# A change to a kernel

A Trainium2 kernel in Tile. Each change is traced through the code before it is run; then its result is given, and at the end why.

## The inputs

From the reference program:

~~~python
D_MODEL = 1024
BATCH = 1
SEQ = 512
DEPTH = 1
D_CONV = D_MODEL // 2
CONV_WIDTH = 31
GROUP_DIM = 64
N_HEADS = 8
N_KV_HEADS = 2
HEAD_DIM = 64
D_ATTN = N_HEADS * HEAD_DIM
D_KV = N_KV_HEADS * HEAD_DIM
WINDOW = 128
BLOCK = 128
D_IN = 2 * D_CONV + D_ATTN + 2 * D_KV
N_GROUPS = 4
EXPERTS_PER_GROUP = 8
N_EXPERTS = N_GROUPS * EXPERTS_PER_GROUP
TOP_K = 2
D_EXPERT = D_MODEL // 4
ALPHA = (2.0 * DEPTH) ** 0.25
BETA = (8.0 * DEPTH) ** -0.25
EPS = 1e-5
NEG_INF = -1e30
kernel_name = "hymba_conformer_swa_sink_hmoe_deepnorm_adaln"
_drawn_inputs = setup_inputs
def setup_inputs(seed: int = 0) -> dict:
    key = jax.random.key(seed)
    ks = jax.random.split(key, 32)
    L, D = DEPTH, D_MODEL
    nrm = lambda k, shp, s: jax.random.normal(k, shp, jnp.float32) * s
    col_scale = jnp.concatenate([
        jnp.full((2 * D_CONV,), BETA), jnp.ones((D_ATTN + D_KV,)), jnp.full((D_KV,), BETA)])
    return {
        "x": nrm(ks[0], (BATCH, SEQ, D), 1.0),
        "c": nrm(ks[1], (BATCH, D), 1.0),
        "w_ada": nrm(ks[2], (L, D, 6 * D), 0.5 * D ** -0.5),
        "b_ada": nrm(ks[3], (L, 6 * D), 0.02),
        "w_in": nrm(ks[4], (L, D, D_IN), D ** -0.5) * col_scale,
        "b_in": nrm(ks[5], (L, D_IN), 0.02),
        "conv_w": nrm(ks[6], (L, CONV_WIDTH, D_CONV), CONV_WIDTH ** -0.5),
        "conv_b": nrm(ks[7], (L, D_CONV), 0.02),
        "conv_ln_g": 1.0 + nrm(ks[8], (L, D_CONV), 0.02),
        "conv_ln_b": nrm(ks[9], (L, D_CONV), 0.02),
        "conv_out_g": 1.0 + nrm(ks[10], (L, D_CONV), 0.02),
        "sinks": nrm(ks[11], (L, N_HEADS), 0.5),
        "attn_out_g": 1.0 + nrm(ks[12], (L, D_ATTN), 0.02),
        "w_out": nrm(ks[13], (L, D_CONV + D_ATTN, D), (D_CONV + D_ATTN) ** -0.5 * BETA),
        "b_out": nrm(ks[14], (L, D), 0.02),
        "ln1_g": 1.0 + nrm(ks[15], (L, D), 0.02),
        "ln1_b": nrm(ks[16], (L, D), 0.02),
        "w_router_group": nrm(ks[17], (L, D, N_GROUPS), D ** -0.5),
        "b_router_group": nrm(ks[18], (L, N_GROUPS), 0.01),
        "w_router_expert": nrm(ks[19], (L, D, N_EXPERTS), D ** -0.5),
        "b_router_expert": nrm(ks[20], (L, N_EXPERTS), 0.01),
        "w_gate": nrm(ks[21], (L, N_EXPERTS, D, D_EXPERT), D ** -0.5 * BETA),
        "w_up": nrm(ks[22], (L, N_EXPERTS, D, D_EXPERT), D ** -0.5 * BETA),
        "w_down": nrm(ks[23], (L, N_EXPERTS, D_EXPERT, D), D_EXPERT ** -0.5 * BETA),
        "ln2_g": 1.0 + nrm(ks[24], (L, D), 0.02),
        "ln2_b": nrm(ks[25], (L, D), 0.02),
    }
def setup_inputs(seed=0):
    import zlib
    import numpy as np
    out = dict(_drawn_inputs(seed))
    spreads = {}
    factors = {'b_ada': 4.806,
     'b_in': 5.545,
     'conv_b': 7.882,
     'conv_ln_g': 8.0,
     'conv_ln_b': 8.0,
     'conv_out_g': 8.0,
     'sinks': 8.0,
     'attn_out_g': 8.0,
     'b_out': 8.0,
     'ln1_g': 2.848,
     'ln1_b': 2.85,
     'w_router_group': 4.556,
     'b_router_group': 8.0,
     'w_router_expert': 4.519,
     'b_router_expert': 8.0,
     'w_gate': 4.15,
     'w_up': 3.991,
     'w_down': 4.012,
     'ln2_g': 2.859,
     'ln2_b': 2.806}
    for name, (base, spread) in spreads.items():
        noise = np.random.default_rng([zlib.crc32(name.encode()), seed]).standard_normal(out[name].shape)
        drawn = base * np.exp(spread * noise) if base else spread * noise
        out[name] = __import__('jax').numpy.asarray(drawn.astype(out[name].dtype))
    for name, factor in factors.items():
        out[name] = (out[name] * factor).astype(out[name].dtype)
    return out
~~~

## The kernel

This version passes the check below. Parts that the changes do not touch are left out, as marked.

~~~python
from contextlib import ExitStack
import concourse.bass as bass
import concourse.tile as tile
from concourse import mybir
from concourse.masks import make_identity
from concourse._compat import with_exitstack
F32 = mybir.dt.float32
F32R = mybir.dt.float32r
BF = mybir.dt.bfloat16
I32 = mybir.dt.int32
U32 = mybir.dt.uint32
AF = mybir.ActivationFunctionType
ALU = mybir.AluOpType
ET = mybir.EngineType
AX = mybir.AxisListType
P = 128
SEQ = 512
D = 1024
NB = 4
KD = 8
NE = 32
FE = 256
DC = 512
TAPS = 31
ALPHA = 2.0 ** 0.25
EPS = 1e-5
BIGN = -1e30
NOSLOT = 4096.0
@with_exitstack
def hymba_block(ctx, tc, x, c, w_ada, b_ada, w_in, b_in, conv_w, conv_b, conv_ln_g, conv_ln_b,
# ... lines 31 to 37 left out
    def pool(name, bufs=1, **kw):
        return ctx.enter_context(tc.tile_pool(name=name, bufs=bufs, **kw))
# ... lines 40 to 44 left out
    ps = ps1.enter_context(tc.tile_pool(name="ps", bufs=1, space=bass.MemoryType.PSUM))
    mid = ExitStack()
    pm_ = mid.enter_context(tc.tile_pool(name="mid", bufs=1))
    p1 = ExitStack()
    ph = p1.enter_context(tc.tile_pool(name="ph", bufs=1, side="right"))
    pc1 = p1.enter_context(tc.tile_pool(name="cst1", bufs=1, side="right"))
    inp = ExitStack()
    pi = inp.enter_context(tc.tile_pool(name="inp", bufs=1, side="right"))
    def psA(name):
        return ps.tile([P, 512], F32, tag="A", name=name, bufs=4)
    def psB(name):
        return ps.tile([P, 512], F32, tag="B", name=name, bufs=2)
    def pstp(name):
        return ps.tile([P, 512], F32, tag="tp", name=name, bufs=2)
    def w4(name, dt=F32):
        return pr.tile([P, D], dt, tag="w4", name=name, bufs=4)
    def k2(name, dt=F32):
        return ph.tile([P, 512], dt, tag="k2", name=name, bufs=3)
    def bcast(ap, n):
        return bass.AP(tensor=ap.tensor, offset=ap.offset, ap=[[0, n]] + [list(a) for a in ap.ap])
    V, S, T, G = nc.vector, nc.scalar, nc.tensor, nc.gpsimd
    class Ring:
        def __init__(self, pl, n):
            self.pl, self.n, self.todo, self.out, self.end = pl, n, [], 0, 0
        def push(self, key, load):
            self.todo.append((key, load))
            self.pump()
        def pump(self):
            while self.todo and self.out < self.end + self.n:
                key, load = self.todo.pop(0)
                ck[key] = self.pl.tile([P, 2048], F32, tag="ck", name="ck_" + "_".join(map(str, key)))
                load(ck[key])
                self.out += 1
        def done(self, n=1):
            self.end += n
            self.pump()
    ck = {}
    RW, RS = Ring(ringW, NRW), Ring(ringS, NRS)
# ... lines 83 to 85 left out
    xacc = cst.tile([P, NB, D], F32, name="xacc")
# ... lines 87 to 93 left out
    small_loads = []
    def later_load(dst, src):
        small_loads.append((dst, src))
    def some(n):
        for _ in range(min(n, len(small_loads))):
            nc.sync.dma_start(*small_loads.pop(0))
    def stage_rows(key, src, n):
        r = nrow[0]
        rows[key] = r
        nrow[0] += n
        later_load(stg[r:r + n, :], src)
# ... lines 105 to 110 left out
    for key, src in (("bq", b_in[0, 1024:1536]), ("ag", attn_out_g[0])):
# ... lines 112 to 117 left out
    bm = pi.tile([P, 2, 512], F32, name="bm")
# ... lines 119 to 121 left out
    sinkb = pc1.tile([P, 8], F32, name="sinkb")
    later_load(sinkb, bcast(sinks[0], P))
    brb = pc1.tile([P, 40], F32, name="brb")
# ... lines 125 to 127 left out
    wr = pc1.tile([P, KD, 40], F32, name="wr")
# ... lines 129 to 131 left out
    l1g = cst.tile([P, KD], F32, name="l1g")
    later_load(l1g, ln1_g[0].rearrange("(p k) -> p k", k=KD))
    l1b = cst.tile([P, KD], F32, name="l1b")
    later_load(l1b, ln1_b[0].rearrange("(p k) -> p k", k=KD))
    def load_ada0(a, i):
        def go(t):
            src = w_ada[2 * i * P:2 * (i + 1) * P, 0:2048].rearrange("(kk p) (v h n) -> p kk v h n", kk=2, v=2, h=2)
            tv = t.rearrange("p (kk v n) -> p kk v n", kk=2, v=2)
            for kk in range(2):
                nc.sync.dma_start(tv[:, kk], src[:, kk, :, a, :])
        return go
    def load_in(c0, c1=None):
        def go(t):
            tv = t.rearrange("p (k c) -> p k c", k=KD)
            if c1 is None:
                nc.sync.dma_start(tv, w_in[:, c0:c0 + 256].rearrange("(k p) c -> p k c", p=P))
            else:
                for s, c_ in enumerate((c0, c1)):
                    nc.sync.dma_start(tv[:, :, s * P:(s + 1) * P], w_in[:, c_:c_ + P].rearrange("(k p) c -> p k c", p=P))
        return go
    def load_ada(s, k):
        return lambda t: nc.sync.dma_start(t, w_ada[k * P:(k + 1) * P, s * 2048:(s + 1) * 2048])
# ... lines 154 to 171 left out
    ident = cst.tile([P, P], F32, name="ident")
    make_identity(nc, ident)
    identb = pc1.tile([P, P], BF, name="identb")
    G.tensor_copy(identb, ident)
    sel = pc1.tile([P, 2], F32, name="sel")
    V.tensor_add(sel, ident[:, 0:64:32], ident[:, 64:128:32])
    bd = pc1.tile([P, P], F32, name="bd")
# ... lines 179 to 181 left out
    on512 = pc1.tile([P, P], F32, name="on512")
    V.memset(on512, 1.0 / DC)
    onesb = cst.tile([P, P], BF, name="onesb")
    V.memset(onesb, 1.0)
    triu = cst.tile([P, P], BF, name="triu")
    G.affine_select(out=triu, in_=onesb, pattern=[[1, P]], compare_op=ALU.is_gt, fill=0.0,
                    base=0, channel_multiplier=-1)
    maskf = k2("maskf")[:, 0:256]
    V.memset(maskf, 0.0)
    G.affine_select(out=maskf[:, 0:128], in_=maskf[:, 0:128], pattern=[[1, P]],
                    compare_op=ALU.is_gt, fill=BIGN, base=0, channel_multiplier=-1)
    G.affine_select(out=maskf[:, 128:256], in_=maskf[:, 128:256], pattern=[[-1, P]],
                    compare_op=ALU.is_ge, fill=BIGN, base=0, channel_multiplier=1)
    maskb = pc1.tile([P, 256], BF, name="maskb")
    G.tensor_copy(maskb, maskf)
    iota1 = cst.tile([P, 512], F32, name="iota1")
    G.iota(iota1, pattern=[[1, 512]], base=1, channel_multiplier=0, allow_small_or_imprecise_dtypes=True)
    iota0 = cst.tile([P, 32], F32, name="iota0")
    G.iota(iota0, pattern=[[1, 32]], base=0, channel_multiplier=0, allow_small_or_imprecise_dtypes=True)
    epst = cst.tile([P, 1], F32, name="epst")
    V.memset(epst, EPS)
    mhalf = cst.tile([P, 1], F32, name="mhalf")
    V.memset(mhalf, -0.5)
    s4 = cst.tile([P, NB, 2, 4], F32, name="s4")
# ... lines 206 to 210 left out
    colc = pc1.tile([P, 24], F32, name="colc")
    V.tensor_copy(colc, tp[:, 0:24])
    sil = pc1.tile([P, KD], F32, name="sil")
    S.activation(sil, colc[:, 0:KD], AF.Silu)
    crep = pc1.tile([P, KD, 32], F32, name="crep")
    V.tensor_copy(crep, sil[:, :, None].to_broadcast([P, KD, 32]))
    bsc1 = pc1.tile([P, KD], F32, name="bsc1")
    V.tensor_scalar(bsc1, colc[:, 16:24], 1.0, None, op0=ALU.add)
    col = pc1.tile([P, 64], F32, name="col")
    cw = pc1.tile([P, NB, 32], F32, name="cw")
    def C(key, i=0, n=1):
        r = rows[key] + i
        return col[:, r:r + n]
    def columns():
        tp = pstp("tp_stg")
        T.transpose(tp[:, 0:64], stg, ident[0:64, 0:64])
        V.tensor_copy(col, tp[:, 0:64])
        tp = pstp("tp_cw")
        for g in range(4):
            T.transpose(tp[:, g * 32:g * 32 + TAPS], cws[:, g * P:(g + 1) * P], ident[:TAPS, :TAPS])
        V.tensor_copy(cw[:, :, 0:TAPS], tp[:, :P].rearrange("p (g t) -> p g t", t=32)[:, :, 0:TAPS])
    xT = ph.tile([P, KD, SEQ], F32, tag="b16", name="xT", bufs=1)
    def x_t(k):
        tp = pstp("tp_x")
        for b in range(NB):
            T.transpose(tp[:, b * P:(b + 1) * P], xacc[:, b, k * P:(k + 1) * P], ident)
        (V.tensor_copy if k % 2 else S.copy)(xT[:, k, :], tp)
    def ada0(acc, a, i):
        t = ck["a0", a, i].rearrange("p (kk v n) -> p kk v n", kk=2, v=2)
        for kk in range(2):
            for v in range(2):
                j = 2 * kk + v
                T.matmul(acc[j * 32:(j + 1) * 32, :], crep[:, 2 * i + kk, :], t[:, kk, v, :], start=i == 0,
                         stop=i == 3, tile_position=(0, j * 32))
        RS.done()
    sh1 = pc1.tile([P, KD], F32, name="sh1")
    sc1 = pc1.tile([P, KD], F32, name="sc1")
    def finish0(acc, a):
        ms = k2("ms0")
        V.tensor_copy(ms, acc)
        pc = pstp("pc0")[:, 0:8]
        for q in range(4):
            T.matmul(pc[:, 2 * q:2 * q + 2], ms[:, q * P:(q + 1) * P], sel, start=True, stop=True)
        pv = pc.rearrange("p (q v) -> p v q", v=2)
        ks = slice(4 * a, 4 * a + 4)
        V.tensor_add(sc1[:, ks], pv[:, 1, :], bsc1[:, ks])
        V.tensor_add(sh1[:, ks], pv[:, 0, :], colc[:, 8 + 4 * a:12 + 4 * a])
    hh = pi.tile([P, KD, SEQ], F32R, name="hh")
    hl = pi.tile([P, KD, SEQ], F32R, name="hl")
    def h_hi(k):
        S.activation(hh[:, k, :], xT[:, k, :], AF.Identity, bias=sh1[:, k:k + 1], scale=sc1[:, k:k + 1])
    def h_lo(k):
        V.tensor_scalar(xT[:, k, :], xT[:, k, :], sc1[:, k:k + 1], sh1[:, k:k + 1], op0=ALU.mult, op1=ALU.add)
        V.tensor_sub(hl[:, k, :], xT[:, k, :], hh[:, k, :].bitcast(F32))
    vp = pm_.tile([P, 4, 30 + SEQ], F32, name="vp")
    V.memset(vp[:, :, 0:30], 0.0)
    kT = pm_.tile([P, SEQ], F32, name="kT")
    vt = pm_.tile([P, NB, P], F32, name="vt")
    units = []
    def src_u(g, half):
        return lambda: [ck["u", g].rearrange("p (k c) -> p k c", k=KD)[:, :, half * P:(half + 1) * P]]
    def src_q(j):
        return lambda: [ck["q", s].rearrange("p (k c) -> p k c", k=KD)[:, :, j * 64:(j + 1) * 64] for s in range(2)]
    def src_kv(half):
        return lambda: [ck["kv",].rearrange("p (k c) -> p k c", k=KD)[:, :, half * P:(half + 1) * P]]
    def split(u, a):
        srcs = units[u][1]()
        hi, lo = [pi.tile([P, 512], F32R, tag="w2", name=n, bufs=8).rearrange("p (k c) -> p k c", k=4)
                  for n in ("whi", "wlo")]
        w = P // len(srcs)
        for i, src in enumerate(srcs):
            cs = slice(i * w, (i + 1) * w)
            S.activation(hi[:, :, cs], src[:, 4 * a:4 * a + 4, :], AF.Copy)
            V.tensor_sub(lo[:, :, cs], src[:, 4 * a:4 * a + 4, :], hi[:, :, cs].bitcast(F32))
        return hi, lo
    def mm(acc, w, a):
        hi, lo = w
        for i, (l, r) in enumerate(((hi, hh), (lo, hh), (hi, hl))):
            for k in range(4):
                T.matmul(acc, l[:, k, :], r[:, 4 * a + k, :], start=a == 0 and i == 0 and k == 0,
                         stop=a == 1 and i == 2 and k == 3)
    vtaps, ptaps = [], []
    def conv_groups(gs):
        yps = {}
        def v(g, j):
            if j == 0:
                V.tensor_scalar(y[:, g, :], vp[:, g, 0:SEQ], cw[:, g, 0:1], C("cb", g), op0=ALU.mult, op1=ALU.add)
            else:
                V.scalar_tensor_tensor(y[:, g, :], vp[:, g, j:j + SEQ], cw[:, g, j:j + 1], y[:, g, :],
                                       op0=ALU.mult, op1=ALU.add)
        def p(g, j):
            if j == 1:
                yps[g] = pm_.tile([P, SEQ], F32, tag="yp", name="yp", bufs=2)
                S.activation(yps[g], vp[:, g, j:j + SEQ], AF.Copy, scale=cw[:, g, j:j + 1])
                return
            t = pm_.tile([P, SEQ], F32, tag="yt", name="yt", bufs=2)
            S.activation(t, vp[:, g, j:j + SEQ], AF.Copy, scale=cw[:, g, j:j + 1])
            G.tensor_tensor(yps[g], yps[g], t, op=ALU.add)
        def m(g):
            G.tensor_tensor(y[:, g, :], y[:, g, :], yps[g], op=ALU.add)
# ... lines 311 to 314 left out
    def fill(nv, np_):
        for lst, n in ((vtaps, nv), (ptaps, np_)):
            for _ in range(min(n, len(lst))):
                lst.pop(0)()
    held = {}
    def post_ua(g, acc):
        held[g] = acc
    def post_ub(g, acc):
        sg = pm_.tile([P, 512], F32, tag="sg", name="sg", bufs=2)
        S.activation(sg, acc, AF.Sigmoid, bias=C("bu", 4 + g))
        V.scalar_tensor_tensor(vp[:, g, 30:], held[g], C("bu", g), sg, op0=ALU.add, op1=ALU.mult)
        if g % 2:
            conv_groups((g - 1, g))
        RW.done()
    def post_q(j, acc):
        S.activation(qT[:, j, :], acc, AF.Identity, bias=C("bq", j))
        if j == 3:
            RW.done(2)
    def post_k(acc):
        S.activation(kT, acc, AF.Identity, bias=C("bkv", 0))
    def post_v(acc):
        vT = pm_.tile([P, 512], F32, tag="sg", name="vT", bufs=2)
        S.activation(vT, acc, AF.Identity, bias=C("bkv", 1))
        tp = pstp("tp_v")
        for b in range(NB):
            T.transpose(tp[:, b * P:(b + 1) * P], vT[:, b * P:(b + 1) * P], ident)
        V.tensor_copy(vt.rearrange("p b c -> p (b c)"), tp)
        RW.done()
# ... lines 343 to 349 left out
    modd = dram.tile([2, 4, 512], F32, name="modd")
    flat = modd.rearrange("s j n -> s (j n)")
# ... lines 352 to 367 left out
    def step(n):
        for _ in range(n):
            next(lat, None)
# ... lines 371 to 400 left out
    y = ph.tile([P, KD, SEQ], F32, tag="b16", name="y", bufs=1)
# ... lines 402 to 419 left out
    sh2 = cst.tile([P, KD], F32, name="sh2")
    sc2 = cst.tile([P, KD], F32, name="sc2")
# ... lines 422 to 425 left out
    pa_ = att.enter_context(tc.tile_pool(name="att", bufs=1, side="right", reuse_waits="tile"))
    def load_wo(o):
        def go(t):
            tv = t.rearrange("p (k c) -> p k c", k=2)
            if o < 2:
                nc.sync.dma_start(tv, w_out[o * 256:(o + 1) * 256, :].rearrange("(k p) c -> p k c", p=P))
            else:
                wv = w_out[512:1024, :].rearrange("(s j c) n -> s c j n", s=2, j=4)
                for s in range(2):
                    nc.sync.dma_start(tv[s * 64:(s + 1) * 64], wv[s][:, 2 * (o - 2):2 * (o - 1), :])
        return go
# ... lines 437 to 440 left out
    def exp_table():
        i = S.preload_act_table_set("natural_log_exp_and_others")
        tc.keep_in_program_order(i)
        tc.issue_after(i)
    def rstd(pm, nm):
        rt = pa_.tile([P, 512], F32, tag="t2", name=nm, bufs=4)
        S.activation(rt, pm, AF.Ln, bias=epst)
        S.activation(rt, rt, AF.Exp, scale=-0.5)
        return rt
    sinkj = pc1.tile([P, 8], F32, name="sinkj")
# ... lines 451 to 468 left out
    def soft(b):
        k0 = 0 if b else 1
        sp = st_[b]
        ex = pa_.tile([P, 4, 2, 256], F32, tag="ex", name="ex", bufs=2)
        nm = pa_.tile([P, 8], F32, tag="nm", name="nm", bufs=2)
        es = pa_.tile([P, 8], F32, tag="es", name="es", bufs=2)
        rs = pa_.tile([P, 8], F32, tag="rs", name="rs", bufs=2)
# ... lines 476 to 497 left out
    def values(b):
# ... lines 499 to 501 left out
        for kt in range(k0, 2):
            for s in range(2):
# ... lines 504 to 506 left out
                pT = pa_.tile([P, 512], F32, tag="pT", name="pT", bufs=4)
# ... lines 508 to 514 left out
        sq = pa_.tile([P, 512], F32, tag="t2", name="sqa", bufs=4)
        S.activation(sq, po, AF.Square)
        st_[b] = po, sq
    def att_rms(b):
        po, sq = st_[b]
        pm = pstp("pm")
        T.matmul(pm, bd, sq, start=True, stop=True)
        rt = rstd(pm, "rta")
        for j in range(4):
            js = slice(j * P, (j + 1) * P)
            V.scalar_tensor_tensor(yA[:, j, b * P:(b + 1) * P], po[:, js], C("ag", j), rt[:, js],
                                   op0=ALU.mult, op1=ALU.mult)
    def conv_mean():
        pm = pstp("lnm")
        for g in range(4):
            T.matmul(pm, on512, y[:, g, :], start=g == 0, stop=g == 3)
        for g in range(4):
            V.tensor_sub(y[:, g, :], y[:, g, :], pm)
            S.activation(vp[:, g, 0:512], y[:, g, :], AF.Square)
    def conv_norm():
        pv = pstp("lnv")
        for g in range(4):
            T.matmul(pv, on512, vp[:, g, 0:512], start=g == 0, stop=g == 3)
        rc = rstd(pv, "rc")
        for g in range(4):
            V.tensor_mul(y[:, g, :], y[:, g, :], rc)
    def conv_silu():
        for g in range(4):
            i = S.activation(y[:, g, :], y[:, g, :], AF.Silu, bias=C("cbb", g), scale=C("cg", g))
            tc.keep_in_program_order(i)
            if g == 0:
                tc.issue_after(i)
        exp_table()
        for g in range(4):
            S.activation(vp[:, g, 0:512], y[:, g, :], AF.Square)
    def conv_rms():
        pms = []
        for g in range(4):
            pms.append(psA("rm"))
            T.matmul(pms[g], bd, vp[:, g, 0:512], start=True, stop=True)
        for g in range(4):
            rt = rstd(pms[g], "rtr")
            V.scalar_tensor_tensor(y[:, g, :], y[:, g, :], C("cog", g), rt, op0=ALU.mult, op1=ALU.mult)
# ... lines 558 to 580 left out
    if "yc" in dbg:
        nc.sync.dma_start(dbg["yc"], y)
    mid.close()
    att.close()
    ringB = pool("ringB", NRB, reuse_waits="tile")
    rws = ExitStack()
    pr = rws.enter_context(tc.tile_pool(name="rows", bufs=1, side="right", reuse_waits="tile"))
    row = {}
    for nm_, src in (("g1", flat[0, 0:1024]), ("bo", b_out[0]), ("lg", ln1_g[0]), ("lb", ln1_b[0])):
        row[nm_] = pr.tile([P, D], F32, name="r" + nm_)
        nc.sync.dma_start(row[nm_], bcast(src, P))
    G.tensor_tensor(row["bo"], row["bo"], row["g1"], op=ALU.mult)
    for b in range(NB):
        V.scalar_tensor_tensor(xacc[:, b, :], xacc[:, b, :], ALPHA, row["bo"], op0=ALU.mult, op1=ALU.add)
    G.tensor_scalar(row["lg"], row["lg"], ALPHA, None, op0=ALU.mult)
    G.tensor_scalar(row["lb"], row["lb"], ALPHA, None, op0=ALU.mult)
    seq = [ringW] * NRW + [ringS] * (NRS - 4) + [ringB] * NRB + [ringS] * 4
    NR = len(seq)
    nck = [0]
    W = {}
    def echunk(name, dt=F32):
        t = seq[nck[0] % NR].tile([P, 2048], dt, tag="ck", name=name)
        nck[0] += 1
        return t
    def load_gu(e, a):
        t = echunk(f"gu{e}_{a}").rearrange("p (m k f) -> p m k f", m=2, k=4)
        for m, w in enumerate((w_gate, w_up)):
            nc.sync.dma_start(t[:, m], w[e].rearrange("(p k) f -> p k f", k=KD)[:, 4 * a:4 * a + 4, :])
        W[e, a] = t
    def load_dn(e):
        t = echunk(f"dn{e}").rearrange("p (k n) -> p k n", k=2)
        nc.sync.dma_start(t, w_down[e].rearrange("(k p) n -> p k n", p=P))
        W[e, 2] = t
    loads = []
    for q in range(8):
        es = [8 * j + q for j in range(4)]
        for e in es:
            loads += [lambda e=e, a=a: load_gu(e, a) for a in range(2)] + [lambda e=e: load_dn(e)]
    def emit_loads(upto):
        while loads and nck[0] < upto:
            loads.pop(0)()
    emit_loads(NR - 4)
    xhd = dram.tile([SEQ, D], F32, name="xhd")
# ... lines 624 to 629 left out
    Gc = cst.tile([P, KD], F32, name="Gc")
    Bc = cst.tile([P, KD], F32, name="Bc")
    Aall = cst.tile([P, NB, 32], BF, name="Aall")
    def router_weights():
        tc.keep_in_program_order(V.tensor_scalar(sc2, sc2, 1.0, None, op0=ALU.add))
        V.tensor_mul(Gc, l1g, sc2)
        V.tensor_mul(Bc, l1b, sc2)
        V.tensor_add(Bc, Bc, sh2)
        Bb = w4("Bb").rearrange("p (k t) -> p k t", k=KD)
        V.tensor_copy(Bb, Bc[:, :, None].to_broadcast([P, KD, P]))
        pl = pstp("tp_rb")
        for k in range(KD):
            T.matmul(pl[:, 0:40], Bb[:, k, :], wr[:, k, :], start=k == 0, stop=k == KD - 1)
        V.tensor_add(brb, brb, pl[:, 0:40])
        V.tensor_mul(wr, wr, Gc[:, :, None].to_broadcast([P, KD, 40]))
    def small(nm, n, dt=F32):
        return pr.tile([P, n], dt, tag=f"s_{nm}{n}", name=nm, bufs=2 if nm in ("mv", "ve", "rst", "nmr", "st") else 1)
    sx = {}
    def oproj(b, hf):
        t = xacc[:, b, :]
        if hf == 0:
            sx[b, "st"] = small("st", 12)
        st = sx[b, "st"]
        fs = slice(hf * 512, (hf + 1) * 512)
# ... lines 654 to 657 left out
        V.tensor_mul(tm, po, row["g1"][:, fs])
        V.tensor_add(t[:, fs], t[:, fs], tm)
        V.bn_stats(st[:, hf * 6:(hf + 1) * 6], t[:, fs])
    def norm1(b):
        t = xacc[:, b, :]
        mv = small("mv", 2)
        V.bn_aggr(mv, sx[b, "st"])
        ve = small("ve", 1)
        V.tensor_scalar(ve, mv[:, 1:2], EPS, None, op0=ALU.add)
        rst = small("rst", 1)
        G.tensor_tensor(rst, ve, mhalf, op=ALU.pow)
        nmr = small("nmr", 1)
        V.scalar_tensor_tensor(nmr, mv[:, 0:1], -1.0, rst, op0=ALU.mult, op1=ALU.mult)
        xh = w4("xh")
        xhv = xh.rearrange("t (k p) -> t p k", p=P)
        tv = t.rearrange("t (p k) -> t p k", k=KD)
        h = P if b < NB - 1 else P // 2
        S.activation(xhv[:, 0:h], tv[:, 0:h], AF.Identity, bias=nmr, scale=rst)
        if h < P:
            V.tensor_scalar(xhv[:, h:], tv[:, h:], rst, nmr, op0=ALU.mult, op1=ALU.add)
        nc.sync.dma_start(xhd[b * P:(b + 1) * P, :], xh)
        G.tensor_tensor(tv, xhv, row["lg"].rearrange("t (p k) -> t p k", k=KD), op=ALU.mult)
        G.tensor_tensor(t, t, row["lb"], op=ALU.add)
        sx[b, "xh"] = xh
    def logits(b, pl):
        xh = sx[b, "xh"]
        xhT = w4("xhT").rearrange("p (k t) -> p k t", k=KD)
        for hf in range(2):
            tp = pstp("tp_h")
            for q in range(4):
                T.transpose(tp[:, q * P:(q + 1) * P], xh[:, (4 * hf + q) * P:(4 * hf + q + 1) * P], ident)
            (V.tensor_copy if hf else S.copy)(xhT[:, 4 * hf:4 * hf + 4, :].rearrange("p k t -> p (k t)"), tp)
        for k in range(KD):
            T.matmul(pl, xhT[:, k, :], wr[:, k, :], start=k == 0, stop=k == KD - 1)
    def route(bs, pl, back):
        n = len(bs)
        b0 = bs[0]
        lg = small("lg", 40 * n).rearrange("p (b c) -> p b c", b=n)
        V.tensor_add(lg, pl, brb[:, None, :].to_broadcast([P, n, 40]))
        g8 = small("g8", 8 * n).rearrange("p (b c) -> p b c", b=n)
        gi = small("gi", 8 * n, U32).rearrange("p (b c) -> p b c", b=n)
# ... lines 699 to 720 left out
        E = small("E", 64 * n).rearrange("p (c e) -> p c e", e=32)
# ... lines 722 to 736 left out
        es = small("es", n)
# ... lines 738 to 749 left out
        V.tensor_scalar(rk, rk, 1.0, None, op0=ALU.add)
        for i, b in enumerate(bs):
            L = pr.tile([P, 2, 4, 32], F32R, tag="L", name="L", bufs=2)
# ... lines 753 to 756 left out
            for k in range(2):
                R = k2("R", F32R)
# ... lines 759 to 768 left out
    def nothing():
        pass
# ... lines 771 to 782 left out
    NS = 8 + 4 * 32
    tk = cst.tile([P, NS], F32, name="tk")
    gt = cst.tile([P, NS], F32, name="gt")
    tk2 = cst.tile([P, 32], F32, name="tk2")
    gt2 = cst.tile([P, 32], F32, name="gt2")
    ixa = cst.tile([P, NS], F32, name="ixa")
    idx = cst.tile([P, NS], I32, name="idx")
    def index(c0, c1):
        V.tensor_scalar(ixa[:, c0:c1], tk[:, c0:c1], 0.0, NOSLOT, op0=ALU.is_equal, op1=ALU.mult)
        V.scalar_tensor_tensor(idx[:, c0:c1], tk[:, c0:c1], -1.0, ixa[:, c0:c1], op0=ALU.add, op1=ALU.add)
# ... lines 793 to 795 left out
    p1.close()
    mo = pool("mo", side="right", reuse_waits="tile")
    xgb, xgx = [], []
    for lst, n in ((xgb, 1), (xgx, NX + 1)):
        for i in range(n):
            t = mo.tile([P, D], F32, name=f"xg{n}_{i}")
            G.memset(t, 0.0)
            lst.append(t)
    def gather(slot, t, r=P):
        G.indirect_dma_start(out=t[0:r], out_offset=None, in_=xhd,
                             in_offset=bass.IndirectOffsetOnAxis(ap=idx[0:r, slot:slot + 1], axis=0),
                             bounds_check=SEQ - 1, oob_is_err=False)
# ... lines 808 to 810 left out
    cnt = cst.tile([P, 32], I32, name="cnt")
    V.tensor_copy(cnt, pcn)
    tmp = mo.tile([P, 4, 512], F32, name="gs")
# ... lines 814 to 830 left out
    V.tensor_copy(tmp[:, 3, :], psx)
    xsl = tmp[:, 3, :].rearrange("p (j a e) -> p j a e", j=4, a=4)
    V.tensor_copy(tk[:, 8:NS].rearrange("p (j e) -> p j e", j=4), xsl[:, :, 0, :])
    index(8, NS)
    V.tensor_add(gt[:, 8:NS].rearrange("p (j e) -> p j e", j=4), xsl[:, :, 1, :], xsl[:, :, 2, :])
    if "xhd" in dbg:
        nc.sync.dma_start(dbg["xhd"], xhd)
        nc.sync.dma_start(dbg["x1d"].rearrange("(b p) n -> p b n", p=P), xacc)
        nc.sync.dma_start(dbg["tk"], tk)
        nc.sync.dma_start(dbg["gt"], gt)
        nc.sync.dma_start(dbg["cnt"], cnt)
    ps1.close()
    pe = pool("pe", space=bass.MemoryType.PSUM, reuse_waits="tile")
    def psR(name):
        return pe.tile([P, 512], F32, tag="r", name=name, bufs=7)
    ctx.enter_context(tc.manual_schedule())
    g2r = mo.tile([P, D], F32, name="g2r")
    nc.sync.dma_start(g2r, bcast(flat[1, 1024:2048], P))
    sel2 = mo.tile([P, 64], F32, name="sel2")
    V.tensor_add(sel2, ident[:, 0:64], ident[:, 64:128])
    def to_xt(xg, nm="x", n=P):
        xt = mo.tile([P, KD, P], F32, name="xt" + nm)[:, :, 0:n]
        for hf in range(2):
            tp = psR("tp_g")
            for q in range(4):
                T.transpose(tp[:, q * n:(q + 1) * n], xg[0:n, (4 * hf + q) * P:(4 * hf + q + 1) * P], ident[0:n, 0:n])
            for q in range(4):
                k = 4 * hf + q
                if q < XTA:
                    S.activation(xt[:, k, :], tp[:, q * n:(q + 1) * n], AF.Identity, bias=Bc[:, k:k + 1],
                                 scale=Gc[:, k:k + 1])
                else:
                    V.tensor_scalar(xt[:, k, :], tp[:, q * n:(q + 1) * n], Gc[:, k:k + 1], Bc[:, k:k + 1],
                                    op0=ALU.mult, op1=ALU.add)
        return xt
    def one_hot(tcol):
        oh = mo.tile([P, SEQ], F32R, tag="oh", name="oh", bufs=NOH)
        V.tensor_scalar(oh, iota1, tcol, None, op0=ALU.is_equal)
        return oh
    def fold(e, eng=G):
        eng.tensor_tensor(W[e, 2], W[e, 2], g2r[:, None, :].to_broadcast([P, 2, D]), op=ALU.mult)
    def scaled(pys, gate):
        ys = []
        for n in range(2):
            yh = mo.tile([P, 512], F32R, tag="yh", name="yh", bufs=2)
            yl = mo.tile([P, 512], F32R, tag="yl", name="yl", bufs=2)
            S.activation(yh, pys[n], AF.Copy, scale=gate)
            V.scalar_tensor_tensor(yl, pys[n], gate, yh.bitcast(F32), op0=ALU.mult, op1=ALU.subtract)
            ys.append((yh, yl))
        return ys
    def add(pc, b, n):
        fs = slice(n * 512, (n + 1) * 512)
        V.tensor_add(xacc[:, b, fs], xacc[:, b, fs], pc)
    def combine(oh, ys):
        for n in range(2):
            pcs = [psR("pc") for b in range(NB)]
            for i in range(2):
                for b, pc in enumerate(pcs):
                    T.matmul(pc, oh[:, b * P:(b + 1) * P], ys[n][i], start=i == 0, stop=i == 1)
            for b, pc in enumerate(pcs):
                add(pc, b, n)
    def extra(slot, e, xt):
        at = mo.tile([P, 2, P], F32, tag="at", name="at", bufs=1)
        oh = one_hot(tk[:, slot:slot + 1])
        def a_t(a, k):
            tp = psR("tp_a")
            T.transpose(tp[:, 0:P], a, ident)
            V.tensor_copy(at[:, k, :], tp[:, 0:P])
        gus = [psR("gu0"), psR("gu1")]
        for h in range(2):
            for k in range(KD):
                T.matmul(gus[h][:, 0:FE], xt[:, k, :], W[e, k // 4][:, :, k % 4, h * P:(h + 1) * P],
                         start=k == 0, stop=k == KD - 1)
                if h and k == 4:
                    a_t(a, 0)
            a = mo.tile([P, P], F32, tag="a", name="a", bufs=2)
            S.activation(a, gus[h][:, 0:P], AF.Silu)
            V.tensor_mul(a, a, gus[h][:, P:FE])
        pys = [psR("py0"), psR("py1")]
        for k in range(2):
            if k:
                a_t(a, 1)
            for n in range(2):
                T.matmul(pys[n], at[:, k, :], W[e, 2][:, k, n * 512:(n + 1) * 512], start=k == 0, stop=k == 1)
        combine(oh, scaled(pys, gt[:, slot:slot + 1]))
    def extra64(e, xt):
        at = mo.tile([P, 2, P], F32, tag="at", name="at", bufs=1)
        oh = one_hot(tk2[:, e:e + 1])
        def part(h):
            gp = psR("gp2")
            for k in range(4):
                for i in range(2):
                    T.matmul(gp[i * 64:(i + 1) * 64, 0:FE], xt[:, 2 * k + i, :],
                             W[e, k // 2][:, :, (2 * k + i) % 4, h * P:(h + 1) * P],
                             start=k == 0, stop=k == 3, tile_position=(0, i * 64))
            gs = mo.tile([P, FE], F32, tag="gs2", name="gs2", bufs=2)
            S.copy(gs, gp[:, 0:FE])
            return gs
        def act(h, gs):
            ag = psR("ag")
            for i in range(2):
                T.matmul(ag[:, i * 64:(i + 1) * 64], gs[:, i * P:(i + 1) * P], sel2, start=True, stop=True)
            a = mo.tile([P, P], F32, tag="a", name="a", bufs=2)[:, 0:64]
            S.activation(a, ag[:, 0:64], AF.Silu)
            V.tensor_mul(at[:, h, 0:64], a, ag[:, 64:128])
        gs0 = part(0)
        gs1 = part(1)
        act(0, gs0)
        act(1, gs1)
        pys = [psR("py0"), psR("py1")]
        for n in range(2):
            for k in range(2):
                T.matmul(pys[n][k * 64:(k + 1) * 64, :], at[:, k, 0:64], W[e, 2][:, k, n * 512:(n + 1) * 512],
                         start=True, stop=True, tile_position=(0, k * 64))
        combine(oh, scaled(pys, gt2[:, e:e + 1]))
    ENG = [ET.PE, ET.Activation, ET.DVE, ET.Pool]
    ns = {}
    def count(e, engines):
        return nc.values_load(cnt[0:1, e:e + 1], min_val=0, max_val=SEQ, engines=engines,
                              skip_runtime_bounds_check_because="counts of 512 tokens")
    def counts(q):
        if q < 8:
            ns[q] = [count(8 * j + q, ENG) for j in range(4)]
    def fetch(q, j):
        e = 8 * j + q
        n = count(e, [ET.Pool])
        with tc.If(n > 32):
            with tc.If(n > 96) as big:
                gather(8 + e, xgx[j])
            with big.Else():
                gather(8 + e, xgx[j], 64)
    def more(q, j, n):
        e = 8 * j + q
        bufs = [xgx[j], xgx[NX]]
        def block(b):
            if b < 3:
                with tc.If(n > 32 + P * (b + 1)):
                    gather(8 + 32 * (b + 1) + e, bufs[(b + 1) % 2])
            extra(8 + 32 * b + e, e, to_xt(bufs[b % 2]))
            if b < 3:
                with tc.If(n > 32 + P * (b + 1)):
                    block(b + 1)
        with tc.If(n > 32):
            with tc.If(n > 96) as big:
                block(0)
            with big.Else():
                extra64(e, to_xt(bufs[0], n=64))
    def base(q, es, xt, mid, nxt):
        oh = one_hot(tk[:, q:q + 1])
        gu = pe.tile([P, 512], F32, name="gub")
        for k in range(KD):
            for j, e in enumerate(es):
                T.matmul(gu[j * 32:(j + 1) * 32, :], xt[:, k, j * 32:(j + 1) * 32], W[e, k // 4][:, :, k % 4, :],
                         start=k == 0, stop=k == KD - 1, tile_position=(0, j * 32))
            if k == 3:
                mid()
        a = mo.tile([P, FE], F32, name="ab")
        S.activation(a, gu[:, 0:FE], AF.Silu)
        V.tensor_mul(a, a, gu[:, FE:2 * FE])
        xt = nxt()
        at = mo.tile([P, 2, P], F32, name="atb")
        tp = psR("tp_a")
        for k in range(2):
            T.transpose(tp[:, k * P:(k + 1) * P], a[:, k * P:(k + 1) * P], ident)
        V.tensor_copy(at.rearrange("p k t -> p (k t)"), tp[:, 0:2 * P])
        pys = []
        for n in range(2):
            py = psR("py")
            for k in range(2):
                for j, e in enumerate(es):
                    T.matmul(py[j * 32:(j + 1) * 32, :], at[:, k, j * 32:(j + 1) * 32],
                             W[e, 2][:, k, n * 512:(n + 1) * 512], start=k == 0, stop=k == 1,
                             tile_position=(0, j * 32))
            pys.append(py)
        return xt, oh, scaled(pys, gt[:, q:q + 1])
    counts(0)
    for j in range(4):
        fetch(0, j)
    xt = to_xt(xgb[0], "b")
    for q in range(8):
        es = [8 * j + q for j in range(4)]
        if q < 7:
            gather(q + 1, xgb[0])
        for j in range(4):
            fold(es[j])
            more(q, j, ns[q][j])
            if q < 7:
                fetch(q + 1, j)
        xt, oh, ys = base(q, es, xt, lambda: counts(q + 1), (lambda: to_xt(xgb[0], "b")) if q < 7 else (lambda: None))
        if q < 7:
            combine(oh, ys)
        emit_loads(12 * (q + 1) + NR)
    rows2 = echunk("rw").rearrange("p (a n) -> p a n", a=2)
    for i, src in enumerate((ln2_g[0], ln2_b[0])):
        nc.sync.dma_start(rows2[:, i, :], bcast(src, P))
    for b in range(NB):
        t = xacc[:, b, :]
        for n in range(2):
            pc = psR("pc")
            for i in range(2):
                T.matmul(pc, oh[:, b * P:(b + 1) * P], ys[n][i], start=i == 0, stop=i == 1)
            add(pc, b, n)
        st = mo.tile([P, 12], F32, tag="stf", name="stf", bufs=2)
        for hf in range(2):
            V.bn_stats(st[:, hf * 6:(hf + 1) * 6], t[:, hf * 512:(hf + 1) * 512])
        mv = mo.tile([P, 2], F32, tag="mvf", name="mvf", bufs=2)
        V.bn_aggr(mv, st)
        ve = mo.tile([P, 1], F32, tag="vef", name="vef", bufs=2)
        V.tensor_scalar(ve, mv[:, 1:2], EPS, None, op0=ALU.add)
        rst = mo.tile([P, 1], F32, tag="rstf", name="rstf", bufs=2)
        G.tensor_tensor(rst, ve, mhalf, op=ALU.pow)
        nmr = mo.tile([P, 1], F32, tag="nmrf", name="nmrf", bufs=2)
        V.scalar_tensor_tensor(nmr, mv[:, 0:1], -1.0, rst, op0=ALU.mult, op1=ALU.mult)
        S.activation(t, t, AF.Identity, bias=nmr, scale=rst)
        V.tensor_mul(t, t, rows2[:, 0, :])
        V.tensor_add(t, t, rows2[:, 1, :])
        nc.sync.dma_start(out[b * P:(b + 1) * P, :], t)
TCK = dict(schedule_with_timeline_sim=True)
NPT = 12
NVF = 5
NPF = 3
NRW = 3
NRS = 5
NRB = 7
NX = 4
NOH = 2
XTA = 4
_INS = ['x', 'c', 'w_ada', 'b_ada', 'w_in', 'b_in', 'conv_w', 'conv_b', 'conv_ln_g', 'conv_ln_b',
        'conv_out_g', 'sinks', 'attn_out_g', 'w_out', 'b_out', 'ln1_g', 'ln1_b', 'w_router_group',
        'b_router_group', 'w_router_expert', 'b_router_expert', 'w_gate', 'w_up', 'w_down', 'ln2_g', 'ln2_b']
_OUTS = [((1, 512, 1024), 'float32')]
def kernel(**inputs):
# ... lines 1063 to 1067 left out
    for name in _INS:
        a = _np.ascontiguousarray(inputs[name])
        arrays[f"in_{name}_dram"] = a
        args.append(nc.dram_tensor(f"in_{name}_dram", a.shape, mybir.dt.from_np(a.dtype), kind="ExternalInput").ap())
    for i, (shape, dtype) in enumerate(_OUTS):
        dt = mybir.dt.from_np(_np.dtype(dtype))
        args.append(nc.dram_tensor(f"out_{i}_dram", shape, dt, kind="ExternalOutput").ap())
# ... lines 1075 to 1079 left out
~~~

## The check

Each version is built for the chip and then run in the instruction-level simulator with its race detector on. The run must end, and the outputs must be finite and agree with the reference within bounds. A version can fail by a data race, a semaphore race, a deadlock, NaN or inf, wrong values, a read of memory that it has not written, or a refusal by the build. The simulator fills memory that was never written with NaN and refuses most reads of bytes that still belong to an earlier tile. Tile gives a tile its slot at its first write; tiles of one tag take their slots in the order in which the code first writes them, while other ready work may be reordered; a deadlock over slots is found when the kernel is built.

## Change 1, to the kernel above

~~~diff
--- before.py
+++ after.py
@@ -586,14 +586,13 @@
     rws = ExitStack()
     pr = rws.enter_context(tc.tile_pool(name="rows", bufs=1, side="right", reuse_waits="tile"))
     row = {}
-    for nm_, src in (("g1", flat[0, 0:1024]), ("bo", b_out[0]), ("lg", ln1_g[0]), ("lb", ln1_b[0])):
+    for nm_, src in (("g1", flat[0, 0:1024]), ("bo", b_out[0]), ("lg", ln1_g[0])):
         row[nm_] = pr.tile([P, D], F32, name="r" + nm_)
         nc.sync.dma_start(row[nm_], bcast(src, P))
     G.tensor_tensor(row["bo"], row["bo"], row["g1"], op=ALU.mult)
     for b in range(NB):
         V.scalar_tensor_tensor(xacc[:, b, :], xacc[:, b, :], ALPHA, row["bo"], op0=ALU.mult, op1=ALU.add)
     G.tensor_scalar(row["lg"], row["lg"], ALPHA, None, op0=ALU.mult)
-    G.tensor_scalar(row["lb"], row["lb"], ALPHA, None, op0=ALU.mult)
     seq = [ringW] * NRW + [ringS] * (NRS - 4) + [ringB] * NRB + [ringS] * 4
     NR = len(seq)
     nck = [0]
@@ -677,7 +676,6 @@
             V.tensor_scalar(xhv[:, h:], tv[:, h:], rst, nmr, op0=ALU.mult, op1=ALU.add)
         nc.sync.dma_start(xhd[b * P:(b + 1) * P, :], xh)
         G.tensor_tensor(tv, xhv, row["lg"].rearrange("t (p k) -> t p k", k=KD), op=ALU.mult)
-        G.tensor_tensor(t, t, row["lb"], op=ALU.add)
         sx[b, "xh"] = xh
     def logits(b, pl):
         xh = sx[b, "xh"]
@@ -846,6 +844,8 @@
     ctx.enter_context(tc.manual_schedule())
     g2r = mo.tile([P, D], F32, name="g2r")
     nc.sync.dma_start(g2r, bcast(flat[1, 1024:2048], P))
+    l1br = tmp[:, 2:4, :].rearrange("p a n -> p (a n)")
+    nc.sync.dma_start(l1br, bcast(ln1_b[0], P))
     sel2 = mo.tile([P, 64], F32, name="sel2")
     V.tensor_add(sel2, ident[:, 0:64], ident[:, 64:128])
     def to_xt(xg, nm="x", n=P):
@@ -869,13 +869,19 @@
         return oh
     def fold(e, eng=G):
         eng.tensor_tensor(W[e, 2], W[e, 2], g2r[:, None, :].to_broadcast([P, 2, D]), op=ALU.mult)
-    def scaled(pys, gate):
+    def scaled(pys, gate, g2=False):
         ys = []
         for n in range(2):
             yh = mo.tile([P, 512], F32R, tag="yh", name="yh", bufs=2)
             yl = mo.tile([P, 512], F32R, tag="yl", name="yl", bufs=2)
-            S.activation(yh, pys[n], AF.Copy, scale=gate)
-            V.scalar_tensor_tensor(yl, pys[n], gate, yh.bitcast(F32), op0=ALU.mult, op1=ALU.subtract)
+            if g2:
+                t = tmp[:, n, :]
+                V.scalar_tensor_tensor(t, pys[n], gate, g2r[:, n * 512:(n + 1) * 512], op0=ALU.mult, op1=ALU.mult)
+                S.copy(yh, t)
+                V.tensor_sub(yl, t, yh.bitcast(F32))
+            else:
+                S.activation(yh, pys[n], AF.Copy, scale=gate)
+                V.scalar_tensor_tensor(yl, pys[n], gate, yh.bitcast(F32), op0=ALU.mult, op1=ALU.subtract)
             ys.append((yh, yl))
         return ys
     def add(pc, b, n):
@@ -912,7 +918,7 @@
                 a_t(a, 1)
             for n in range(2):
                 T.matmul(pys[n], at[:, k, :], W[e, 2][:, k, n * 512:(n + 1) * 512], start=k == 0, stop=k == 1)
-        combine(oh, scaled(pys, gt[:, slot:slot + 1]))
+        combine(oh, scaled(pys, gt[:, slot:slot + 1], e % 8 == 7))
     def extra64(e, xt):
         at = mo.tile([P, 2, P], F32, tag="at", name="at", bufs=1)
         oh = one_hot(tk2[:, e:e + 1])
@@ -942,7 +948,7 @@
             for k in range(2):
                 T.matmul(pys[n][k * 64:(k + 1) * 64, :], at[:, k, 0:64], W[e, 2][:, k, n * 512:(n + 1) * 512],
                          start=True, stop=True, tile_position=(0, k * 64))
-        combine(oh, scaled(pys, gt2[:, e:e + 1]))
+        combine(oh, scaled(pys, gt2[:, e:e + 1], e % 8 == 7))
     ENG = [ET.PE, ET.Activation, ET.DVE, ET.Pool]
     ns = {}
     def count(e, engines):
@@ -975,76 +981,111 @@
                 block(0)
             with big.Else():
                 extra64(e, to_xt(bufs[0], n=64))
-    def base(q, es, xt, mid, nxt):
-        oh = one_hot(tk[:, q:q + 1])
+    def base(q, xt):
+        es = [8 * j + q for j in range(4)]
+        last = q == 7
         gu = pe.tile([P, 512], F32, name="gub")
-        for k in range(KD):
-            for j, e in enumerate(es):
-                T.matmul(gu[j * 32:(j + 1) * 32, :], xt[:, k, j * 32:(j + 1) * 32], W[e, k // 4][:, :, k % 4, :],
-                         start=k == 0, stop=k == KD - 1, tile_position=(0, j * 32))
-            if k == 3:
-                mid()
+        def gate_up(ks, js):
+            for k in ks:
+                for j in js:
+                    T.matmul(gu[j * 32:(j + 1) * 32, :], xt[:, k, j * 32:(j + 1) * 32], W[es[j], k // 4][:, :, k % 4, :],
+                             start=k == 0, stop=k == KD - 1, tile_position=(0, j * 32))
+        def down(py, n, js):
+            for k in range(2):
+                for j in js:
+                    T.matmul(py[j * 32:(j + 1) * 32, :], at[:, k, j * 32:(j + 1) * 32],
+                             W[es[j], 2][:, k, n * 512:(n + 1) * 512], start=k == 0, stop=k == 1,
+                             tile_position=(0, j * 32))
+        if last:
+            gate_up(range(KD), range(3))
+            more(q, 3, ns[q][3])
+            for b in range(NB):
+                V.scalar_tensor_tensor(xacc[:, b, :], l1br, ALPHA, xacc[:, b, :], op0=ALU.mult, op1=ALU.add)
+            gate_up(range(KD), [3])
+            oh = one_hot(tk[:, q:q + 1])
+        else:
+            oh = one_hot(tk[:, q:q + 1])
+            gate_up(range(4), range(4))
+            counts(q + 1)
+            gate_up(range(4, KD), range(4))
         a = mo.tile([P, FE], F32, name="ab")
         S.activation(a, gu[:, 0:FE], AF.Silu)
         V.tensor_mul(a, a, gu[:, FE:2 * FE])
-        xt = nxt()
+        if last:
+            nxt = [[residual(b, n) for n in range(2)] for b in range(2)]
+        else:
+            nxt = to_xt(xgb[0], "b")
         at = mo.tile([P, 2, P], F32, name="atb")
         tp = psR("tp_a")
         for k in range(2):
             T.transpose(tp[:, k * P:(k + 1) * P], a[:, k * P:(k + 1) * P], ident)
         V.tensor_copy(at.rearrange("p k t -> p (k t)"), tp[:, 0:2 * P])
-        pys = []
-        for n in range(2):
-            py = psR("py")
-            for k in range(2):
-                for j, e in enumerate(es):
-                    T.matmul(py[j * 32:(j + 1) * 32, :], at[:, k, j * 32:(j + 1) * 32],
-                             W[e, 2][:, k, n * 512:(n + 1) * 512], start=k == 0, stop=k == 1,
-                             tile_position=(0, j * 32))
-            pys.append(py)
-        return xt, oh, scaled(pys, gt[:, q:q + 1])
+        pys = [psR("py") for n in range(2)]
+        for js in [[0, 1, 2], [3]] if last else [[0, 1, 2, 3]]:
+            for n in range(2):
+                down(pys[n], n, js)
+        return nxt, oh, scaled(pys, gt[:, q:q + 1], last)
+    def residual(b, n):
+        pc = psR("pc")
+        T.matmul(pc, ident, xacc[:, b, n * 512:(n + 1) * 512], start=True, stop=False, skip_group_check=True)
+        return pc
     counts(0)
     for j in range(4):
         fetch(0, j)
     xt = to_xt(xgb[0], "b")
     for q in range(8):
-        es = [8 * j + q for j in range(4)]
         if q < 7:
             gather(q + 1, xgb[0])
         for j in range(4):
-            fold(es[j])
-            more(q, j, ns[q][j])
+            if q < 7:
+                fold(8 * j + q)
+            if q < 7 or j < 3:
+                more(q, j, ns[q][j])
             if q < 7:
                 fetch(q + 1, j)
-        xt, oh, ys = base(q, es, xt, lambda: counts(q + 1), (lambda: to_xt(xgb[0], "b")) if q < 7 else (lambda: None))
+        xt, oh, ys = base(q, xt)
         if q < 7:
             combine(oh, ys)
         emit_loads(12 * (q + 1) + NR)
     rows2 = echunk("rw").rearrange("p (a n) -> p a n", a=2)
     for i, src in enumerate((ln2_g[0], ln2_b[0])):
         nc.sync.dma_start(rows2[:, i, :], bcast(src, P))
+    def f_small(nm, n):
+        return mo.tile([P, n], F32, tag=nm, name=nm, bufs=2)
+    def f_add(b):
+        G.tensor_tensor(xacc[:, b, :], xacc[:, b, :], rows2[:, 1, :], op=ALU.add)
+        nc.sync.dma_start(out[b * P:(b + 1) * P, :], xacc[:, b, :])
+    pcs = xt
     for b in range(NB):
+        if b >= len(pcs):
+            pcs.append([residual(b, n) for n in range(2)])
+        st = f_small("stf", 12)
+        for n in range(2):
+            pc = pcs[b][n]
+            for i in range(2):
+                T.matmul(pc, oh[:, b * P:(b + 1) * P], ys[n][i], start=False, stop=i == 1, skip_group_check=True)
+            V.bn_stats(st[:, n * 6:(n + 1) * 6], pc)
+        mv = f_small("mvf", 2)
+        V.bn_aggr(mv, st)
+        ve = f_small("vef", 1)
+        V.tensor_scalar(ve, mv[:, 1:2], EPS, None, op0=ALU.add)
+        rst = f_small("rstf", 1)
+        G.tensor_tensor(rst, ve, mhalf, op=ALU.pow)
+        if b:
+            f_add(b - 1)
         t = xacc[:, b, :]
         for n in range(2):
-            pc = psR("pc")
-            for i in range(2):
-                T.matmul(pc, oh[:, b * P:(b + 1) * P], ys[n][i], start=i == 0, stop=i == 1)
-            add(pc, b, n)
-        st = mo.tile([P, 12], F32, tag="stf", name="stf", bufs=2)
-        for hf in range(2):
-            V.bn_stats(st[:, hf * 6:(hf + 1) * 6], t[:, hf * 512:(hf + 1) * 512])
-        mv = mo.tile([P, 2], F32, tag="mvf", name="mvf", bufs=2)
-        V.bn_aggr(mv, st)
-        ve = mo.tile([P, 1], F32, tag="vef", name="vef", bufs=2)
-        V.tensor_scalar(ve, mv[:, 1:2], EPS, None, op0=ALU.add)
-        rst = mo.tile([P, 1], F32, tag="rstf", name="rstf", bufs=2)
-        G.tensor_tensor(rst, ve, mhalf, op=ALU.pow)
-        nmr = mo.tile([P, 1], F32, tag="nmrf", name="nmrf", bufs=2)
-        V.scalar_tensor_tensor(nmr, mv[:, 0:1], -1.0, rst, op0=ALU.mult, op1=ALU.mult)
-        S.activation(t, t, AF.Identity, bias=nmr, scale=rst)
-        V.tensor_mul(t, t, rows2[:, 0, :])
-        V.tensor_add(t, t, rows2[:, 1, :])
-        nc.sync.dma_start(out[b * P:(b + 1) * P, :], t)
+            fs = slice(n * 512, (n + 1) * 512)
+            V.scalar_tensor_tensor(t[:, fs], pcs[b][n], mv[:, 0:1], rows2[:, 0, fs], op0=ALU.subtract, op1=ALU.mult)
+        if b < NB - 1:
+            S.activation(t, t, AF.Copy, scale=rst)
+        else:
+            V.scalar_tensor_tensor(t[:, 0:512], t[:, 0:512], rst, rows2[:, 1, 0:512], op0=ALU.mult, op1=ALU.add)
+            S.activation(t[:, 512:D], t[:, 512:D], AF.Copy, scale=rst)
+            G.tensor_tensor(t[:, 512:D], t[:, 512:D], rows2[:, 1, 512:D], op=ALU.add)
+            for n in range(2):
+                fs = slice(n * 512, (n + 1) * 512)
+                nc.sync.dma_start(out[b * P:(b + 1) * P, fs], t[:, fs])
 TCK = dict(schedule_with_timeline_sim=True)
 NPT = 12
 NVF = 5
~~~

### Trace

1. Hunks in order.
- Hunk 1 drops the tile `row["lb"]`, its DMA and its ALPHA scaling from pool `rows`.
- Hunk 2 drops `G.tensor_tensor(t, t, row["lb"], op=ALU.add)` from `norm1`.
- Hunk 3 adds `l1br`, a view of `tmp[:, 2:4, :]` (fp32, 1024 columns), loaded by DMA from `ln1_b`.
- Hunk 4 gives `scaled` a `g2` branch that writes `tmp[:, n, :]`, n = 0, 1, and reads `pys[n]` and `g2r`.
- Hunks 5 and 6 pass `e % 8 == 7` from `extra` and `extra64`.
- Hunk 7 rewrites `base` for q = 7, adds `residual` (tag "r", `bufs=7`), skips `fold` for q = 7, and rewrites the final LayerNorm to read PSUM.

2. Is the `ln1_b` term added exactly once? The old code added ALPHA·`ln1_b` in `norm1`. The new line `V.scalar_tensor_tensor(xacc[:, b, :], l1br, ALPHA, xacc[:, b, :], op0=ALU.mult, op1=ALU.add)` adds the same for b = 0..3, under `if last:` and outside any `tc.If`. `l1br` has natural column order, as has `xacc`. After `norm1`, routing uses `xh`, and up to the new line the printed accesses to `xacc`, the debug dump apart, are additions. Lines 771 to 782 and 814 to 830 are left out. The term commutes with the expert additions, so the sum is unchanged.

3. Who writes `l1br` before it is read? `nc.sync.dma_start(l1br, bcast(ln1_b[0], P))` overwrites `tmp[:, 2:4]`, whose printed earlier readers are the `tk` and `gt` lines through `xsl = tmp[:, 3, :]`. Both are accesses to one tile and are traced in that order, so the DMA waits on them. The `g2` branch writes `tmp[:, 0]` and `tmp[:, 1]` only, disjoint from columns 2 and 3. `tmp` now lives to the end but is its own tag in `mo`, so no space is added.

4. Is `g2r` applied once per expert? For q < 7, `fold(8 * j + q)` scales `W[e, 2]` and `g2` is false. For q = 7 the experts are 7, 15, 23, 31; there is no fold, and `e % 8 == 7` and `last` are both true. Then t = (pys·gate)·`g2r[:, n*512:(n+1)*512]`. The fold scaled output columns, so the product is the same. The VectorE instruction has one PSUM tensor input, one SBUF tensor input and a pointer scalar. The Trainium skill, "PSUM — Partial Sum Buffer", allows one tensor input from PSUM, which holds here. `S.copy(yh, t)` writes F32R from SBUF and `V.tensor_sub` forms the remainder, so hi + lo = t.

5. Does the open `gu` group survive `more(7, 3, ...)`? `gate_up(range(KD), range(3))` runs k = 0..7 on partitions 0-95, and each quadrant's group is started and stopped. `gu` has its own tag, so it holds the eighth bank (7 + 1 = 8). `more` touches only "r" tiles. `gate_up(range(KD), [3])` starts on partitions 96-127. A start clears bits only in the quadrants it writes and leaves data alone, so quadrants 0-2 keep their sums. `xt` is tile "xtb" and `more` uses "xtx", so it is intact. `oh` is taken after `more`, which keeps it clear of the `NOH = 2` rotation inside the branch.

6. Tag "r" slots for q = 7, seven available, with tiles in order of first write.
- r00, r01, r10, r11 come from `residual` and take slots 1-4. Each lives until the `scalar_tensor_tensor` of its block.
- `tp_a` takes slot 5 and is freed by `V.tensor_copy(at...)`.
- `pys[0]` and `pys[1]` take slots 6 and 7. They are first written in js = [0, 1, 2], n = 0 then 1, and are freed by `scaled`, which with `g2` reads each once.
- The peak is 4 + 1 + 2 = 7, equal to `bufs=7`.

7. Final loop. b = 0 and b = 1 use existing tiles, since `len(pcs)` is 2. At b = 2, r20 and r21 are the 8th and 9th tiles of this run. Even if they had to wait for the slots of r00 and r01, the last readers of those were traced in trip 0. At b = 3, `len(pcs)` is 3, so r30 and r31 are new tiles as well, and r10 and r11 were last read in trip 1. Those readers need `mv` (VectorE), `rows2` (DMA) and matmuls earlier in the TensorE stream, and none waits on a later residual. No cycle over slots forms.

8. Is the seeded accumulation right? `T.matmul(pc, ident, xacc[:, b, ...], start=True, stop=False, ...)` writes all 128 partitions × 512 columns, one full bank, giving identᵀ·xacc and setting every written-bit. The same page names an identity matmul with the start flag as the way to seed a nonzero value. Each r tile owns its bank, so the `tp_a` transposes and the `py` starts clear other banks. The two later matmuls with `start=False` add hi and lo. One accumulation now mixes an fp32 matmul with F32R matmuls. The Trainium skill does not say this is refused, and the accumulator is fp32 in both cases. What `skip_group_check` accepts is not printed.

9. Is `xacc` complete when `residual` reads it? All `combine` calls for q < 7, the three `more(7, j)` calls in the loop, `more(7, 3)` and the `l1br` additions are traced before r00. For b = 2, 3, `residual` reads block b before trip b overwrites it. The write `t[:, fs]` in trips 0 and 1 follows the residual read of the same bytes, a write-after-read on one tile that Tile orders.

10. Final arithmetic. t = (pc − mean)·`rows2[:, 0]`, then ·`rst`, then + `rows2[:, 1]`, which equals the LayerNorm. `bn_stats` reads 512 fp32 columns from PSUM on VectorE. `f_add(b - 1)` runs in trips 1, 2, 3 for blocks 0, 1, 2, each after that block's `S.activation`. GpSimd operands `xacc`, `rows2`, `ve`, `mhalf` are all in SBUF. Block 3 adds the bias per half, on VectorE for columns 0-511 and GpSimd for 512-1023, and two DMAs cover both halves. The small tags have `bufs=2`: `rst` of trip b is last read in trip b, before trip b + 2 needs the slot.

11. Weight ring. NR = 3 + 1 + 7 + 4 = 15, and the `emit_loads` calls are unchanged. After q = 6 the limit is 99, so all 96 chunks are emitted before q = 7. `rw` is chunk 96, position 96 mod 15 = 6 in `ringB`, following chunk 81 (81 // 12 = 6, a q = 6 chunk). That chunk is freed before q = 7, so the reordering does not delay it. `counts(q + 1)` still runs for q < 7, and the dropped `counts(8)` did nothing.

12. Weighing. No fault follows from the printed lines. The riskiest new access is the accumulation onto r00..r11, held open across `tp_a` and `pys` with all seven slots in use. It is closed by `bufs=7` and by `start=True` over the whole bank in `residual`. The remaining exposure is a build objection to the mixed group, or to `gu` being written on both sides of a conditional block. The forecast is a pass.

Verdict before the run: it passes the check (chance of passing: 77 in 100).

### Result

The version passed the check.

## Why change 1 passed

A near version deadlocked:

~~~text
DeadlockException: Deadlock detected!
Tile oh_19789 (needed by I-19763, BassTileConditionalBlock from kernel.py::979) is waiting for a slot of tag 'oh' (without tag= or offset=, a tile's tag is its name) of pool 'mo' (bufs=2); only 1 of that tag's slots is held (by oh_19736), but this control-flow block can't start until as many are free as its body uses.
If the tiles on a line above must be live at the same time, raise bufs= for their tag or give some of them another tag.
  line 1115, in kernel: with tile.TileContext(nc, **TCK) as tc:
~~~

From that version to this one:

~~~diff
--- before.py
+++ after.py
@@ -985,5 +985,4 @@
         es = [8 * j + q for j in range(4)]
         last = q == 7
-        oh = one_hot(tk[:, q:q + 1])
         gu = pe.tile([P, 512], F32, name="gub")
         def gate_up(ks, js):
@@ -1004,5 +1003,7 @@
                 V.scalar_tensor_tensor(xacc[:, b, :], l1br, ALPHA, xacc[:, b, :], op0=ALU.mult, op1=ALU.add)
             gate_up(range(KD), [3])
+            oh = one_hot(tk[:, q:q + 1])
         else:
+            oh = one_hot(tk[:, q:q + 1])
             gate_up(range(4), range(4))
             counts(q + 1)
@@ -1027,5 +1028,5 @@
     def residual(b, n):
         pc = psR("pc")
-        T.matmul(pc, ident, xacc[:, b, n * 512:(n + 1) * 512], start=True, stop=False)
+        T.matmul(pc, ident, xacc[:, b, n * 512:(n + 1) * 512], start=True, stop=False, skip_group_check=True)
         return pc
     counts(0)
~~~

The new order in `base` puts `more(q, 3, ns[q][3])`, a conditional block, in the middle of the q = 7 trip. That block takes tiles of tag "oh" in `extra` and `extra64`, and the tag has `bufs=NOH` with `NOH = 2`.

The deciding rule comes from the message: this control-flow block cannot start until as many slots of tag "oh" are free as its body uses. In the near version `oh = one_hot(tk[:, q:q + 1])` stood at the top of `base`. That tile, likely `oh_19736`, held one of the two slots until the final loop's matmuls, which come after the block. One slot was free, which by the message was too few for `I-19763`, likely the `more(7, 3)` block, so `oh_19789` never got a slot and the build found the deadlock.

Here the `last` branch takes `oh` after `gate_up(range(KD), [3])`. The earlier "oh" tiles have their last readers in `combine` calls traced before the block, so both slots come free for it. The `else` branch keeps the early `one_hot` safely, since `base` holds no `tc.If` for q < 7. The original kernel also took `oh` first in `base`, protected because every `more` call preceded `base`.

The trace in hindsight. Step 5 decided it: `oh` is taken after `more`. It spoke of a rotation, while the message's rule is that the block waits until as many slots are free as its body uses. One count is too high. Step 6 gives a peak of 4 + 1 + 2 = 7 live "r" tiles, but the `py` matmuls read `at`, which `V.tensor_copy(at...)` writes as the last read of `tp_a`, so `tp_a` is dead before `pys[0]` is first written. At most 4 + 2 = 6 are live, and step 12's "all seven slots in use" overstates it too; the slip is on the safe side and leaves the verdict as it was. These counts of step 11 hold: NR = 15, limit 99, 96 mod 15 = 6. Steps 2 and 3 rested partly on left-out lines, and step 8 noted that what `skip_group_check` accepts is not printed. The pass settles both doubts of step 12 for the build and simulator: the mixed fp32 and F32R group, and `gu` written on both sides of the block. The chip was not run.

To carry over. When a reordering moves a `tc.If` block into the life of a tile, list every tag the block's body allocates and check that no tile of such a tag is held across the block unless `bufs` covers the body's slots plus the held one.
